# A change to a kernel

A Trainium2 kernel in raw Bass. Each change is traced through the code before it is run; then its result is given, and at the end why.

## The inputs

From the reference program:

~~~python
D_MODEL = 1024
BATCH = 1
SEQ = 1024
DEPTH = 1
D_CONV = D_MODEL // 2
D_ATTN = D_MODEL - D_CONV
D_MIX = D_CONV + D_ATTN
HEAD_DIM = 64
N_HEADS = D_ATTN // HEAD_DIM
CONV_GROUPS = D_CONV // HEAD_DIM
CONV_WIDTH = 3
ROPE_DIM = HEAD_DIM // 4
ROPE_THETA = 500000.0
N_IDX_HEADS = 8
IDX_DIM = 64
TOPK_MAX = 256
Q_BLOCK = 128
EPS = 1e-6
kernel_name = "hybrid_conv_dsa_parallel_heads"
SPLIT_SIZES = [D_CONV, D_CONV, D_CONV, D_CONV,
               D_ATTN, D_ATTN, D_ATTN, D_ATTN,
               N_IDX_HEADS * IDX_DIM, IDX_DIM, N_IDX_HEADS]
D_IN = sum(SPLIT_SIZES)
_drawn_inputs = setup_inputs
def setup_inputs(seed: int = 0) -> dict:
    key = jax.random.key(seed)
    ks = jax.random.split(key, 14)
    f32 = jnp.float32
    x = jax.random.normal(ks[0], (BATCH, SEQ, D_MODEL), f32)
    c = jax.random.normal(ks[1], (BATCH, D_MODEL), f32)
    offsets = jax.random.randint(ks[2], (BATCH, 1), 0, 1024, dtype=jnp.int32)
    positions = (jnp.arange(SEQ, dtype=jnp.int32)[None, :] + offsets).astype(jnp.int32)
    w_ada = jax.random.normal(ks[3], (D_MODEL, 3 * D_MODEL), f32) * (0.5 * D_MODEL ** -0.5)
    b_ada = jax.random.normal(ks[4], (3 * D_MODEL,), f32) * 0.1
    norm_in = 1.0 + 0.05 * jax.random.normal(ks[5], (D_MODEL,), f32)
    w_in = jax.random.normal(ks[6], (D_MODEL, D_IN), f32) * (D_MODEL ** -0.5)
    conv_w = jax.random.normal(ks[7], (CONV_WIDTH, D_CONV), f32) * (CONV_WIDTH ** -0.5)
    conv_b = jax.random.normal(ks[8], (D_CONV,), f32) * 0.02
    gn_conv = 1.0 + 0.05 * jax.random.normal(ks[9], (D_CONV,), f32)
    gn_attn = 1.0 + 0.05 * jax.random.normal(ks[10], (D_ATTN,), f32)
    w_out = jax.random.normal(ks[11], (D_MIX, D_MODEL), f32) * (D_MIX ** -0.5)
    norm_f = 1.0 + 0.05 * jax.random.normal(ks[12], (D_MODEL,), f32)
    return {"x": x, "c": c, "positions": positions, "w_ada": w_ada, "b_ada": b_ada,
            "norm_in": norm_in, "w_in": w_in, "conv_w": conv_w, "conv_b": conv_b,
            "gn_conv": gn_conv, "gn_attn": gn_attn, "w_out": w_out, "norm_f": norm_f}
def setup_inputs(seed=0):
    import zlib
    import numpy as np
    out = dict(_drawn_inputs(seed))
    spreads = {}
    factors = {'conv_b': 8.0, 'gn_conv': 7.071, 'gn_attn': 7.071}
    for name, (base, spread) in spreads.items():
        noise = np.random.default_rng([zlib.crc32(name.encode()), seed]).standard_normal(out[name].shape)
        drawn = base * np.exp(spread * noise) if base else spread * noise
        out[name] = __import__('jax').numpy.asarray(drawn.astype(out[name].dtype))
    for name, factor in factors.items():
        out[name] = (out[name] * factor).astype(out[name].dtype)
    return out
~~~

## The kernel

This version passes the check below. Parts that the changes do not touch are left out, as marked.

~~~python
from contextlib import ExitStack
import numpy as np
import concourse.bass as bass
from concourse import mybir
P = 128
D = 1024
S = 1024
KT = D // P
NB = S // P
HD = 64
NH = 8
NIH = 8
NT = 4
# ... lines 14 to 16 left out
HALF = 512
# ... lines 18 to 36 left out
    for _ in range(3):
# ... lines 38 to 41 left out
UNITS = ([("ik", 0)] + [("iq", t) for t in range(NT)] + [("aq", 0), ("ak", 0)]
         + [("aq", t) for t in range(1, NT)] + [("ak", t) for t in range(1, NT)] + [("av", t) for t in range(NT)]
         + [(s, t) for t in range(NT) for s in ("cc", "cu", "cb", "cz")] + [("az", t) for t in range(NT)])
NU = len(UNITS)
# ... lines 46 to 49 left out
    after = {
        ("iq", 0): [("iwt", 0)],
        ("ak", 0): [("idx", 2)],
        ("aq", 1): [("idx", 3)],
        ("aq", 2): [("idx", 4)],
        ("aq", 3): [("idx", 5)],
# ... lines 56 to 92 left out
def spilled(m):
    return 16 * sum(4 if TURNED[x][1] == 0 else 2 * len(pieces(TURNED[x][1])) for x in range(m % 2, m + 1, 2))
SCORES_IN = {UNIT[u]: (i, 1, 4 if i == 2 else 0)
             for i, u in enumerate((("aq", 1), ("aq", 2), ("aq", 3), ("ak", 1), ("ak", 2), ("ak", 3)), 2)}
GATE_IN = {UNIT[u]: kt for kt, u in zip(range(0, KT, 2), (("cz", 2), ("cc", 3), ("cu", 3), ("cb", 3)))}
# ... lines 98 to 104 left out
STEPS = 12
# ... lines 106 to 108 left out
FIRST_LOGITS = {2: 0, 3: 1, 4: 2, 5: 3, 6: 4, 10: 5, 12: 6, 14: 7}
TMP_AT, OUT_AT = 4, 5
LAST = 2 * STEPS * (NH - 1)
# ... lines 112 to 124 stand in the diff
        for i, x in enumerate(at):
            out.setdefault(2 * STEPS * (h - 1) + x, []).append(NB * h + i)
    return out
LOGITS = places(LOGITS_AT)
# ... lines 129 to 138 stand in the diff
        used = [0]
        def at(name, shape, dt, kb):
            off = base + int(kb * 1024)
            assert off % 32 == 0
            return nc.alloc_sbuf_tensor_at(name, shape, dt, offset=off)
        def sem(name):
            return ctx.enter_context(nc.semaphore(name))
        arena = ctx.enter_context(nc.sbuf_tensor("arena", [P, 207 * 256], F32))
        hH = at("hH", [P, KT, S], F32R, 0)
        hL = at("hL", [P, KT, S], F32R, 32)
        wo = at("wo", [P, KT, D], F32, 32)
        raw = at("raw", [P, NRAW, KT, P], F32, 64)
        wH = at("wH", [P, 2, KT, P], F32R, 76)
        wL = at("wL", [P, 2, KT, P], F32R, 84)
# ... lines 153 to 198 left out
        VV = at("VV", [P, NB, NH, 2 * HD], F32R, 113)
        vfull = at("vfull", [P, NB, NH, 2 * HD], F32, 113)
# ... lines 201 to 208 left out
        yconv = at("yconv", [P, NT, S], F32, 189)
        qs = [at(f"qs{i}", [P, S], F32R, kb) for i, kb in enumerate((145, 157))]
        ks1 = [at(f"ks1_{i}", [P, S], F32R, kb) for i, kb in enumerate((149, 161))]
        ks2 = [at(f"ks2_{i}", [P, S], F32R, kb) for i, kb in enumerate((153, 165))]
        prob = [[at(f"prob0_{b}", [P, (b + 1) * P], F32, kb) for b, kb in enumerate((101, 101.5, 102.5, 104))],
                [at(f"prob1_{b}", [P, (b + 5) * P], F32, kb) for b, kb in enumerate((186, 65.5, 68.5, 72))]]
        phH = at("phH", [P, NPH, HALF], F32R, 80)
        phL = at("phL", [P, 2, HALF], F32R, 86)
        tmp = at("tmp", [P, HALF], F32, 76)
        nmx = at("nmx", [P, NB * NH], F32, 111.75)
        den = at("den", [P, NT, 2, NB], F32, 112.75)
        dsq = at("dsq", [P, 2, NB], F32, 112)
# ... lines 221 to 244 stand in the diff
        s_wa = [sem(f"s_wa{i}") for i in range(4)]
        s_ones = sem("s_ones"); s_csilu = sem("s_csilu"); s_sumsq = sem("s_sumsq")
        s_std = sem("s_std"); s_xn = sem("s_xn")
# ... lines 248 to 253 left out
        s_unit = sem("s_unit"); s_evac = sem("s_evac")
# ... lines 255 to 265 left out
        s_cvp = sem("s_cvp"); s_cvd = sem("s_cvd"); s_cvr = sem("s_cvr"); s_cvn = sem("s_cvn")
        s_pad = sem("s_pad")
        s_wo = sem("s_wo"); s_woH = sem("s_woH"); s_woL = sem("s_woL"); s_woLd = sem("s_woLd")
        s_stack = [sem(f"s_stack{i}") for i in range(2)]
        s_vh = sem("s_vh"); s_vv = sem("s_vv")
        s_lg = sem("s_lg"); s_mx = sem("s_mx"); s_exp = sem("s_exp")
        s_tp = sem("s_tp"); s_ph = sem("s_ph"); s_pl = sem("s_pl"); s_pv = sem("s_pv")
        s_tmp = sem("s_tmp"); s_o = sem("s_o")
        s_dsq = sem("s_dsq"); s_dt = sem("s_dt"); s_dc = sem("s_dc"); s_dout = sem("s_dout"); s_din = sem("s_din")
        s_ysq = sem("s_ysq"); s_yss = sem("s_yss"); s_yln = sem("s_yln"); s_yrs = sem("s_yrs")
        s_yg = sem("s_yg"); s_add = sem("s_add"); s_ya = sem("s_ya")
# ... lines 277 to 282 stand in the diff
        s_finh = [sem("s_finh0"), sem("s_finh1")]
        s_res = sem("s_res"); s_fsq = sem("s_fsq"); s_fv = sem("s_fv"); s_fs = sem("s_fs")
# ... lines 285 to 293 left out
        def rows(h):
            return slice(HD * (h % 2), HD * (h % 2) + HD)
        def chunks(sb):
            return [(j, max(0, j - 4 * sb)) for j in range(4 * sb + 4)]
        CH = [(h, sb, j, c) for h in range(NH) for sb in range(2) for j, c in chunks(sb)]
        CH_AT = {u[:3]: n for n, u in enumerate(CH)}
        def last_chunk(g):
            return CH_AT[(g // 2, g % 2, 4 * (g % 2) + 3)]
        TMPS = {2 * last_chunk(g) + 2 + TMP_AT: g for g in range(2 * NH - 1)}
        OUTS = {2 * last_chunk(g) + 2 + OUT_AT: g for g in range(2 * NH - 1)}
        def prob_of(sb, b):
            return prob[sb][b][:]
        def logit_bank(u):
            n = (u % NB + 1) * P
            if u < 4:
                return ps[:, 4 + u, 0:n]
# ... lines 310 to 315 stand in the diff
            return (1, 7)[half]
        def out_pair(b):
            return (2, 0, 4, 6)[b % 4]
        def cols_of(m):
            return slice(IQ0, S) if TURNED[m][0] == "iq" else slice(0, S)
        def turned_low(engine, waits, m, done):
            waits.wait_ge(s_splH, m + 1)
            c = cols_of(m)
            engine.tensor_tensor(hlL[m % 2][:, c], T[m % 2][:, c], hlH[m % 2][:, c].bitcast(F32), ALU.subtract).then_inc(done, 1)
# ... lines 325 to 329 left out
        def wait_h(waits, kt):
            if kt in H_DVE:
                waits.wait_ge(s_hD, H_DVE.index(kt) + 1)
            else:
                waits.wait_ge(s_hA, kt + 1 - sum(x < kt for x in H_DVE))
        block = ctx.enter_context(nc.Block())
        @block.sync
        def _(sp):
# ... lines 338 to 348 left out
            for kt in range(KT):
                if kt >= 4:
                    sp.wait_ge(s_acc, kt - 3)
                sp.dma_start(wa[kt % 4][:], w_ada[kt, :, 0:2 * D]).then_inc(s_wa[kt % 4], 16)
# ... lines 353 to 385 left out
            for kind, n in SCHEDULE:
# ... lines 387 to 390 left out
                if UNITS[n] == ("iq", 1):
                    for src, dst, ready in ((kiH, iks1, s_kiH), (kiL, iks2, s_kiL)):
                        sp.wait_ge(ready, 1)
                        for o in (0, HD):
                            sp.dma_start(dst[o:o + 8, :].bitcast(F32), src[0:8, :].bitcast(F32)).then_inc(s_kidup, 16)
                            sp.dma_start(dst[o + 8:o + HD, :].bitcast(F32), src[HD:HD + 56, :].bitcast(F32)).then_inc(s_kidup, 16)
# ... lines 397 to 409 left out
                if UNITS[n] == ("az", 1):
                    sp.wait_ge(s_grow, 1)
                    sp.dma_start(dgate.rearrange("(o n) -> o n", o=1), grow[:]).then_inc(s_gout, 16)
            sp.wait_ge(s_cvn, NT)
# ... lines 414 to 416 left out
            def spread_den(t):
                sp.wait_ge(s_dc, t + 1)
                sp.dma_start(dd[t], dT[:]).then_inc(s_dout, 16)
                sp.wait_ge(s_dout, 16 * (t + 1))
                if t:
                    sp.wait_ge(s_add, 2 * t)
# ... lines 423 to 428 stand in the diff
                if h >= 2:
                    sp.wait_ge(s_lg, NB * (h - 1))
                for i, dst in enumerate((qs, ks1, ks2)):
                    for half in range(2):
                        part = half if i == 0 else i - 1
# ... lines 434 to 449 stand in the diff
                sp.wait_ge(s_fin, b + 1)
# ... lines 451 to 457 stand in the diff
                sp.dma_start(a["out"][0, P * (NB - 1):P * NB, cols], oe[:, 1, cols]).then_inc(s_out[1], 16)
            sp.wait_ge(s_out[0], 16 * (NB // 2))
            sp.wait_ge(s_out[1], 16 * (NB // 2 + 1))
        @block.tensor
        def _(pe):
            pe.wait_ge(s_const, 16 * 3)
            pe.wait_ge(s_acc, KT)
            pe.wait_ge(s_ones, 1)
            for j in range(2 * KT):
                mm = pe.matmul(ps[:, 0, j:j + 1], acc[:, P * j:P * j + P], onesF[:], start=(j == 0), stop=True,
                               skip_group_check=True)
            mm.then_inc(s_modp, 1)
            def turn_x(kt, t):
                return pe.transpose(two(2 + 2 * (kt % 3))[:, P * t:P * t + P], xin[:, t, P * kt:P * kt + P], identF[:])
            for t in range(NB):
                pe.wait_ge(s_xn, t + 1)
                for kt in range(3):
                    mm = turn_x(kt, t)
                    if t == NB - 1:
                        mm.then_inc(s_xtp, 1)
            for kt in range(3, KT):
                wait_h(pe, kt - 3)
                for t in range(NB):
                    mm = turn_x(kt, t)
                mm.then_inc(s_xtp, 1)
            def unit(n):
# ... lines 484 to 488 left out
                if n == 1:
                    pe.wait_ge(s_hL, KT)
                b, blocks, first = SCORES_IN.get(n, (0, 0, 0))
                scored = 0
                for half in range(2):
                    out = ps[:, 2 * (n % 2) + half, 0:w]
                    cols = slice(S - w * (2 - half), S - w * (1 - half))
                    for kt in range(KT):
# ... lines 497 to 501 left out
                        mm = pe.matmul(out, wL[:, n % 2, kt, :], hH[:, kt, cols], start=False, stop=(kt == KT - 1))
# ... lines 503 to 505 left out
                        while b and at_step > first and scored * (2 * KT - first) < blocks * NIH * (at_step - first):
                            index_scores(b + scored // NIH, scored % NIH)
                            scored += 1
                mm.then_inc(s_unit, 1)
            def logits(u):
# ... lines 511 to 517 left out
                elif u == 4:
                    pe.wait_ge(s_evac, NU - 1)
                elif 5 <= u < NB:
                    pe.wait_ge(s_exp, (2, 4, 5)[u - 5])
                elif u == NB:
                    pe.wait_ge(s_exp, NB)
                elif u > NB:
                    pe.wait_ge(s_exp, u - 1)
                    if u == NB + 1:
                        pe.wait_ge(s_evac, NU)
                if h >= 2 and h % 2 == 0 and i == 5:
# ... lines 529 to 534 stand in the diff
                    e = min(n, o + HALF)
                    pe.matmul(dst[:, o:e], q, ks1[h % 2][:, o:e], start=True, stop=False)
                    mm = pe.matmul(dst[:, o:e], q, ks2[h % 2][:, o:e], start=False, stop=True)
                mm.then_inc(s_lg, 1)
            def index_scores(i, h):
# ... lines 540 to 550 left out
                for o in range(0, n, HALF):
                    e = min(n, o + HALF)
                    q = iqs[:, h, P * i - IQ0:P * i - IQ0 + P]
                    pe.matmul(dst[:, o:e], q, iks1[:, o:e], start=True, stop=False)
                    mm = pe.matmul(dst[:, o:e], q, iks2[:, o:e], start=False, stop=True)
                mm.then_inc(s_idx, 1)
            for kind, n in SCHEDULE:
                if kind == "unit":
                    unit(n)
                elif kind == "iwt":
                    pe.wait_ge(s_evac, 1)
                    for b in range(NB):
                        mm = pe.transpose(ps[:, 4, NIH * b:NIH * b + NIH], Tik[32:40, P * b:P * b + P], identF[32:40, 32:40])
                    mm.then_inc(s_iwt, 1)
                elif kind == "gate":
                    pe.wait_ge(s_gacc, KT)
                    for half in range(2):
                        mm = pe.matmul(ps[0:1, 6 + half, :], onesF[:], gacc[:, HALF * half:HALF * half + HALF], start=True, stop=True)
                    mm.then_inc(s_gp, 1)
                elif kind == "most":
                    if n == 0:
                        pe.wait_ge(s_need, 1)
                        pe.wait_ge(s_v, NT)
                        pe.transpose(ps[0:NI, 6, 0:P], need, identF[:]).then_inc(s_mt, 1)
                    else:
                        pe.wait_ge(s_mc, 1)
                        pe.transpose(ps[0:1, 6, P:P + NI], count[0:NI, 0:1], identF[0:NI, 0:NI]).then_inc(s_mt, 1)
                elif kind == "vt":
# ... lines 579 to 583 left out
                    for b in range(NB):
                        mm = pe.transpose(two(4 + 2 * (n % 2))[:, P * b:P * b + P], vst[:, n % 2, P * b:P * b + P], identF[:])
                    mm.then_inc(s_vt, 1)
                elif kind == "cn":
# ... lines 588 to 592 left out
                    for half in range(2):
                        mm = pe.matmul(ps[:, 4 + half, :], pairs[:], conv0[:, HALF * half:HALF * half + HALF], start=True, stop=True)
                    mm.then_inc(s_cvp, 1)
            def turn(k):
                h, sb, j, c = CH[k]
                if j == 0:
                    pe.wait_ge(s_exp, NB * h + 4 * sb + 4 if k else NB)
                if k >= 2:
                    pe.wait_ge(s_pl, k - 1)
                for b in range(c, 4):
                    mm = pe.transpose(ps[:, 4 + k % 2, P * b:P * b + P], prob_of(sb, b)[:, P * j:P * j + P], identF[:])
                mm.then_inc(s_tp, 1)
            def values(k):
                h, sb, j, c = CH[k]
                g = 2 * h + sb
                pe.wait_ge(s_pl, k + 1)
                if k == 0:
                    pe.wait_ge(s_vv, NT)
                if j == 0 and g >= 2:
                    pe.wait_ge(s_o, g - 1)
                out = ps[:, 6 + sb, P * c:HALF]
                pe.matmul(out, VV[:, j, h, :], phH[:, k % NPH, P * c:HALF], start=(j == 0), stop=False, skip_group_check=True)
                pe.matmul(out, VV[:, j, h, :], phL[:, k % 2, P * c:HALF], start=False, stop=(j == 4 * sb + 3),
                          skip_group_check=True).then_inc(s_pv, 1)
            def denominators(t):
                pe.wait_ge(s_dsq, t + 1)
                pe.transpose(ps[0:16, 1, 0:P], dsq[:].rearrange("p e b -> p (e b)"), identF[:]).then_inc(s_dt, 1)
            def group_sums(t, half):
# ... lines 621 to 626 stand in the diff
                    pe.wait_ge(s_o, 2 * NH)
                pe.matmul(ps[:, sums_bank(t, half), :], pairs[:], ysq[half][:], start=True, stop=True).then_inc(s_yss, 1)
            def out_step(b, part, half, ct):
                n = Y_AT[(b, part)]
# ... lines 631 to 640 stand in the diff
                        if half:
                            pe.wait_ge(s_add, 2 * NT - 1)
                    elif b == 2:
                        pe.wait_ge(s_pl, len(CH))
                    elif half == 0:
# ... lines 646 to 666 stand in the diff
                        out_step(b, part, half, ct)
            early = 0
            for k in range(len(CH)):
# ... lines 670 to 672 left out
                if k >= PV_LAG:
                    values(k - PV_LAG)
                for u in LOGITS.get(2 * k + 1, ()):
                    logits(u)
                if 2 * k + 1 in DENS_AT:
# ... lines 678 to 683 stand in the diff
                        early += 1
            for k in range(len(CH) - PV_LAG, len(CH)):
                values(k)
            out_part(2, 0)
            group_sums(NT - 1, 1)
            out_part(3, 0)
# ... lines 690 to 696 stand in the diff
            A = nc.scalar.activation
            act.wait_ge(s_const, 16 * 3)
            A(csilu, vec[:, V_C:V_C + KT], ACT.Silu).then_inc(s_csilu, 1)
            def split_high(n):
                act.wait_ge(s_raw[n % NRAW], 16 * (n // NRAW + 1))
                if n >= 2:
                    act.wait_ge(s_unit, n - 1)
                m = P
                A(wH[:, n % 2, :, 0:m], raw[:, n % NRAW, :, 0:m], ACT.Copy).then_inc(s_wH, 1)
# ... lines 706 to 711 left out
            for lo_t, hi_t in X_GROUPS:
# ... lines 713 to 715 left out
                A(rstd[:, lo_t:hi_t], sumsq[:, lo_t:hi_t], ACT.Sqrt, scale=1.0 / D, bias=vec[:, V_EPS:V_EPS + 1]).then_inc(s_std, 1)
            act.wait_ge(s_amp, 1)
            for kt in range(KT):
# ... lines 719 to 723 left out
                A(hH[:, kt, :], xT[:, kt, :], ACT.Copy).then_inc(s_hH, 1)
            split_high(1)
            def evacuate(n):
                sec, t = UNITS[n]
                act.wait_ge(s_unit, n + 1)
                src = two(2 * (n % 2))
                if sec == "ik":
                    A(Tik[:], src, ACT.Copy)
                    A(swapk[0:HD, :], src[HD:P, :], ACT.Copy)
                    A(swapk[HD:P, :], src[0:HD, :], ACT.Copy).then_inc(s_evac, 1)
                elif UNITS[n] in TURN_AT:
# ... lines 735 to 741 left out
                    mm = A(out, halves, ACT.Copy)
                    if t == 0:
                        if sec != "iq":
                            act.wait_ge(s_rot, 2 if sec == "aq" else 3)
                        for g in range(2):
# ... lines 747 to 749 left out
                            mm = A(out, halves[HD - HD * g:P - HD * g], ACT.Copy)
# ... lines 751 to 817 left out
            for kind, n in SCHEDULE[1:]:
# ... lines 819 to 845 left out
                elif kind == "vt":
                    act.wait_ge(s_vt, n + 1)
                    src = two(4 + 2 * (n % 2)).rearrange("p (b g d) -> p b g d", b=NB, g=2)
                    for g in range(2):
                        A(VV[:, :, 2 * n + g, HD * g:HD * g + HD], src[:, :, g, :], ACT.Copy).then_inc(s_vh, 1)
                    for g in range(2):
                        mm = A(vfull[:, :, 2 * n + g, HD - HD * g:2 * HD - HD * g], src[:, :, g, :], ACT.Copy)
                    mm.then_inc(s_v, 1)
# ... lines 854 to 858 left out
            def split_prob(k):
                h, sb, j, c = CH[k]
                act.wait_ge(s_tp, k + 1)
                if k >= NPH:
                    act.wait_ge(s_pv, k - NPH + 1)
                A(phH[:, k % NPH, P * c:HALF], ps[:, 4 + k % 2, P * c:HALF], ACT.Copy).then_inc(s_ph, 1)
            def other_half(g):
                h, sb = g // 2, g % 2
                r, d = rows(h), rows(h + 1)
                act.wait_ge(s_pv, last_chunk(g) + 1)
                if g >= 1:
                    act.wait_ge(s_o, g)
                A(tmp[r, :], ps[d, 6 + sb, :], ACT.Copy).then_inc(s_tmp, 1)
            def pair_cols(t, half):
                return azs[:, t, :] if half is None else azs[:, t, HALF * half:HALF * half + HALF]
# ... lines 874 to 877 left out
            def pair_root(t, half=None):
                act.wait_ge(s_yln, t + (half or 0) + 1)
# ... lines 880 to 903 stand in the diff
                        weights(u)
                    if x in TMPS:
                        other_half(TMPS[x])
                    if x in OUT_HIGH_AT:
                        out_high(OUT_HIGH_AT[x])
                if k == 1:
# ... lines 910 to 916 stand in the diff
                    A(azs[:, NT - 1, :], azs[:, NT - 1, :], ACT.Silu).then_inc(s_az, 1)
                if k == LAST // 2 + 6:
                    pair_log(0)
                if k == LAST // 2 + 7:
# ... lines 921 to 937 stand in the diff
            pair_root(NT - 1, 1)
            def last_block():
                for half in range(2):
                    act.wait_ge(s_resh, half + 1)
                    cols = slice(HALF * half, HALF * half + HALF)
                    A(xe[:, 1, cols], te[:, 1, cols], ACT.Square, accum_out=finh[:, half:half + 1]).then_inc(s_fsq, 1)
                act.wait_ge(s_fv, NB)
                A(finr[:, NB - 1:NB], fin[:, NB - 1:NB], ACT.Sqrt, scale=1.0 / D, bias=vec[:, V_EPS:V_EPS + 1]).then_inc(s_fs, 1)
                act.wait_ge(s_fr, 1)
                act.wait_ge(s_rnh, 2)
# ... lines 948 to 954 stand in the diff
                    continue
                act.wait_ge(s_res, b + 1)
                if b >= 2:
                    act.wait_ge(s_out[b % 2], 16 * (b // 2))
                A(oe[:, b % 2, :], te[:, b % 2, :], ACT.Square, accum_out=fin[:, b:b + 1]).then_inc(s_fsq, 1)
# ... lines 960 to 962 left out
        def _(dve):
# ... lines 964 to 973 left out
            def ada_sum(kt):
# ... lines 975 to 977 left out
                else:
                    dve.wait_ge(s_acc, kt)
                    v.scalar_tensor_tensor(acc[:], wa[kt % 4][:], csilu[:, kt:kt + 1], acc[:], ALU.mult, ALU.add).then_inc(s_acc, 1)
# ... lines 981 to 992 left out
            v.scalar_tensor_tensor(amp, amp, 1.0, vec[:, V_NORM:V_NORM + KT], ALU.add, ALU.mult).then_inc(s_amp, 1)
# ... lines 994 to 1143 left out
            def row_max(u):
                i = u % NB
                dve.wait_ge(s_lg, u + 1)
                src = logit_bank(u)
                v.tensor_tensor_reduce(src, src, bias_of(i), -ATT_SCALE, 3.0e38, ALU.add, ALU.min, nmx[:, u:u + 1]).then_inc(s_mx, 1)
            def low_prob(k):
                h, sb, j, c = CH[k]
                dve.wait_ge(s_ph, k + 1)
                if k >= 2:
                    dve.wait_ge(s_pv, k - 1)
                v.tensor_tensor(phL[:, k % 2, P * c:HALF], ps[:, 4 + k % 2, P * c:HALF],
                                phH[:, k % NPH, P * c:HALF].bitcast(F32), ALU.subtract).then_inc(s_pl, 1)
            def head_out(g):
# ... lines 1157 to 1159 left out
                v.tensor_tensor(ya[r, h // 2, HALF * sb:HALF * sb + HALF], ps[r, 6 + sb, :], tmp[r, :], ALU.add).then_inc(s_o, 1)
            def square_den(t):
                dve.wait_ge(s_exp, 2 * NB * (t + 1))
# ... lines 1163 to 1165 left out
            def keep_den(t):
# ... lines 1167 to 1169 left out
                v.tensor_scalar(dT[:], ps[0:16, 1, 0:P], HD * EPS, None, ALU.mult).then_inc(s_dc, 1)
            def pair_gate(t, half=None):
                dve.wait_ge(s_ysq, 2 * t + (half if half is not None else 1) + 1)
                if t == NT - 1:
                    dve.wait_ge(s_az, 1)
                cols = slice(0, S) if half is None else slice(HALF * half, HALF * half + HALF)
                v.scalar_tensor_tensor(ya[:, t, cols], ya[:, t, cols], vec[:, V_GA + t:V_GA + t + 1], azs[:, t, cols],
                                       ALU.mult, ALU.mult).then_inc(s_yg, 1)
            def pair_add(t, half):
# ... lines 1179 to 1181 left out
                cols = slice(HALF * half, HALF * half + HALF)
                v.tensor_tensor(azs[:, t, cols], ps[:, sums_bank(t, half), :], dden[:, cols], ALU.add).then_inc(s_add, 1)
            def pair_scale(t, half=None):
# ... lines 1185 to 1187 left out
                cols = slice(0, S) if half is None else slice(HALF * half, HALF * half + HALF)
                v.tensor_tensor(ya[:, t, cols], ya[:, t, cols], azs[:, t, cols], ALU.mult).then_inc(s_ya, 1)
            def low_out(ct):
                dve.wait_ge(s_woH, ct + 1)
                v.tensor_tensor(hL[:, ct, :], wo[:, ct, :], wo_high(ct).bitcast(F32), ALU.subtract).then_inc(s_woLd, 1)
            def low_y(b, part):
                dve.wait_ge(s_yH, Y_AT[(b, part)] + 1)
# ... lines 1195 to 1200 stand in the diff
                for x in (2 * k, 2 * k + 1):
                    if x % 2:
# ... lines 1203 to 1211 left out
                    if x in GATE_AT:
                        pair_gate(GATE_AT[x])
                    if x == LAST + 17:
# ... lines 1215 to 1235 stand in the diff
            dve.wait_ge(s_gate, 16)
            dve.wait_ge(s_nf, 16)
            for b in range(NB - 1):
                dve.wait_ge(s_op, b + 1)
                if b >= 2:
                    dve.wait_ge(s_fin, b - 1)
                v.tensor_tensor(te[:, b % 2, :], two(out_pair(b)), gate[:], ALU.mult).then_inc(s_og, 1)
                dve.wait_ge(s_og, b + 1)
# ... lines 1244 to 1250 stand in the diff
                dve.wait_ge(s_fs, b + 1)
                link(v.reciprocal(finr[:, b:b + 1], finr[:, b:b + 1]))
                if b >= 2:
                    dve.wait_ge(s_out[b % 2], 16 * (b // 2))
                v.scalar_tensor_tensor(oe[:, b % 2, :], te[:, b % 2, :], finr[:, b:b + 1], normf[:], ALU.mult, ALU.mult).then_inc(s_fin, 1)
            b = NB - 1
            dve.wait_ge(s_xe[1], 16 * (b // 2 + 1))
            dve.wait_ge(s_fsq, b)
            for half in range(2):
                cols = slice(HALF * half, HALF * half + HALF)
# ... lines 1261 to 1264 left out
                v.tensor_tensor(te[:, 1, cols], ps[:, out_pair(b) + half, :], gate[:, cols], ALU.mult).then_inc(s_teh, 1)
                dve.wait_ge(s_teh, half + 1)
                v.tensor_tensor(te[:, 1, cols], te[:, 1, cols], xe[:, 1, cols], ALU.add).then_inc(s_resh, 1)
# ... lines 1268 to 1270 left out
                v.tensor_tensor(oe[:, 1, cols], te[:, 1, cols], normf[:, cols], ALU.mult).then_inc(s_rnh, 1)
            dve.wait_ge(s_fsq, NB + 1)
            v.tensor_tensor(fin[:, b:b + 1], finh[:, 0:1], finh[:, 1:2], ALU.add).then_inc(s_fv, 1)
# ... lines 1274 to 1277 left out
            v.tensor_scalar(oe[:, 1, 0:HALF], oe[:, 1, 0:HALF], finr[:, b:b + 1], None, ALU.mult).then_inc(s_finh[0], 1)
        @block.gpsimd
        def _(pool):
            g = nc.gpsimd
            def split_low(n):
                pool.wait_ge(s_wH, n + 1)
                g.tensor_tensor(wL[:, n % 2, :, :], raw[:, n % NRAW, :, :], wH[:, n % 2, :, :].bitcast(F32),
                                ALU.subtract).then_inc(s_wL, 1)
            split_low(0)
            split_low(1)
            for kind, n in SCHEDULE:
                if kind == "unit":
# ... lines 1290 to 1295 left out
                    if sec == "cb":
# ... lines 1297 to 1303 left out
                        g.tensor_tensor(conv0[:], conv0[:], conv1[:], ALU.add).then_inc(s_cvy, 1)
                        pool.wait_ge(s_cvt, 3 * t + 3)
                        pool.wait_ge(s_cvy, 2 * t + 1)
                        g.tensor_tensor(conv0[:], conv0[:], conv1[:], ALU.add).then_inc(own_pool, 1)
# ... lines 1308 to 1316 left out
                elif kind == "cn":
# ... lines 1318 to 1324 left out
                    g.tensor_tensor(yconv[:, n, :], yconv[:, n, :], convb[:], ALU.mult).then_inc(s_cvn, 1)
# ... lines 1326 to 1332 left out
                if kind == "vt":
                    for e in range(2):
# ... lines 1335 to 1337 left out
                        mm = g.tensor_tensor(VV[:, :, 2 * n + e, o:o + HD], vfull[:, :, 2 * n + e, o:o + HD],
                                             VV[:, :, 2 * n + e, HD - o:2 * HD - o].bitcast(F32), ALU.subtract)
                    mm.then_inc(s_vv, 1)
            def pair_square(t, half):
                pool.wait_ge(s_o, 4 * t + half + 3)
                if t:
                    pool.wait_ge(s_yss, 2 * t + half - 1)
                z = ya[:, t, HALF * half:HALF * half + HALF]
                g.tensor_tensor(ysq[half][:], z, z, ALU.mult).then_inc(s_ysq, 1)
# ... lines 1347 to 1366 stand in the diff
    import concourse.bacc as bacc
    from concourse.bass_utils import run_bass_kernel_spmd
# ... lines 1369 to 1371 left out
    head = np.arange(NH)[:, None] * HD
    first = np.concatenate([(head + r + np.arange(8)).reshape(-1) for r in (0, 8)])
    rest = (head + ROPE + np.arange(NR)).reshape(-1)
    turned = np.concatenate([first, rest])
    plain = np.arange(NH * HD)
    tiles = np.stack([w_in[:, STARTS[s] + (turned if (s, t) in TURN_AT else plain)[P * t:P * t + P]] for s, t in UNITS[1:]])
    w_ik = np.zeros((D, P), np.float32)
# ... lines 1379 to 1384 left out
    for at, v in ((V_C, c), (V_NORM, norm_in), (V_BSH, b_ada[:D]), (V_BSC, b_ada[D:2 * D]), (V_CW, conv_w),
# ... lines 1386 to 1406 left out
~~~

## The check

Each version is built for the chip and then run in the instruction-level simulator with its race detector on. The run must end, and the outputs must be finite and agree with the reference within bounds. A version can fail by a data race, a semaphore race, a deadlock, NaN or inf, wrong values, a read of memory that it has not written, or a refusal by the build. The simulator fills memory that was never written with NaN and refuses most reads of bytes that still belong to an earlier tile. The race detector takes semaphore waits and drains, with what follows from them, as order. Queue order serves between TensorE's matmuls and transposes, except in the row-tile case below; on another engine it does not order a compute instruction's write after an earlier compute instruction's read, whatever the distance. It also counts as data races, when nothing orders them, two engines on one PSUM bank and 32-partition quadrant, reads included; two matmuls from different row tiles of one tiling mode into one bank and quadrant; and two Pool instructions in which different Q7 cores both read or both write the same 16 partitions, the cores being counted from each operand's start partition. A wait on an engine's compute instruction covers its earlier compute instructions. Most reads of SBUF or PSUM bytes last written under another tensor's name are refused, padding included.

## Change 1, to the kernel above

~~~diff
--- before.py
+++ after.py
@@ -112,13 +112,23 @@
 DSQ_AT = {24 * (2 * t + 1) + (9 if t < NT - 1 else 7): t for t in range(NT)}
 DENS_AT = {24 * (2 * t + 1) + (11 if t < NT - 1 else 9): t for t in range(NT)}
 KEEP_AT = {24 * (2 * t + 1) + (13 if t < NT - 1 else 11): t for t in range(NT)}
-SUMS_AT = {24 * (2 * t + 2) + 11 + 4 * half: (t, half) for t in range(NT - 1) for half in range(2)}
+SUMS_AT = {24 * (2 * t + 2) + 13 + 2 * half: (t, half) for t in range(NT - 1) for half in range(2)}
 SUMS_AT[LAST + 17] = (NT - 1, 0)
 GATE_AT = {24 * (2 * t + 2) + 12: t for t in range(NT - 1)}
-ADD_AT = {24 * (2 * t + 2) + 13 + 4 * half: (t, half) for t in range(NT - 1) for half in range(2)}
+ADD_AT = {24 * (2 * t + 2) + 15 + 2 * half: (t, half) for t in range(NT - 1) for half in range(2)}
 ADD_AT[LAST + 19] = (NT - 1, 0)
-OUT_HIGH_AT = {24 * (2 + ct) + 15: ct for ct in range(4)}
-EARLY_PARTS = {4: 2, 5: 2, 6: 2, 7: 3, 8: 3, 10: 2, 11: 2}
+OUT_HIGH_AT = {15 + 2 * ct: ct for ct in range(4)}
+OUT_HIGH_AT.update({LAST + 15 + 2 * ct: 4 + ct for ct in range(4)})
+OUT_LOW_AT = {LAST + 17 + 2 * ct: 4 + ct for ct in range(4)}
+EARLY_PARTS = {3: 1, 4: 2, 5: 2, 6: 2, 7: 1, 9: 2, 10: 3, 11: 3}
+FILLS = {h: (4 + (h - 1) // 2, (h - 1) % 2) for h in range(1, 7)}
+FILLED = tuple(sorted({b for b, _ in FILLS.values()}))
+FILL_STEPS = (2, 3, 4, 5)
+FILL_BANK = 3
+FILL_GATE_AT = {24 * h + 12: h for h in FILLS}
+FILL_ADD_AT = {24 * h + 13: FILLS[h][0] for h in FILLS if FILLS[h][1]}
+FILL_HIGH_AT = {24 * h - 4: FILLS[h][0] for h in FILLS if FILLS[h][1] == 0}
+FILL_LOW_AT = {24 * h - 2: FILLS[h][0] for h in FILLS if FILLS[h][1] == 0}
 def places(at):
     out = {}
     for h in range(1, NH):
@@ -129,10 +139,8 @@
 MAXES = places(MAX_AT)
 EXPS = places(EXP_AT)
 Y_SLOTS = 4
-Y_ORDER = [(b, 0) for b in range(4)] + [(b, 1) for b in range(4)] + [(b, part) for b in range(4, NB) for part in range(2)]
+Y_ORDER = [(b, 0) for b in range(4)] + [(b, 1) for b in range(4)] + [(b, part) for b in range(4, NB) for part in range(b in FILLED, 2)]
 Y_AT = {y: n for n, y in enumerate(Y_ORDER)}
-LATE_OUT = (4, 5, 6, 7)
-LATE_DVE = (5, 7)
 def build(nc, a):
     with ExitStack() as ctx:
         base = 16512
@@ -221,24 +229,30 @@
         dden = at("dden", [P, S], F32, 106)
         dT = at("dT", [16, P], F32, 188.5)
         ya = at("ya", [P, NT, S], F32, 16)
-        woB = at("woB", [P, 4, D], F32R, 64)
+        woB = at("woB", [P, 4, D], F32R, 145)
+        yfH = at("yfH", [P, NT, P], F32R, 48)
+        yfL = at("yfL", [P, NT, P], F32R, 50)
+        part0 = at("part0", [P, D], F32, 52)
+        xf = at("xf", [P, D], F32, 56)
+        gatef = at("gatef", [P, D], F32, 60)
         ysq = [at(f"ysq{i}", [P, HALF], F32, kb) for i, kb in enumerate((90, 205))]
         gw = at("gw", [P, 2, D], F32, 101.25)
         gacc = at("gacc", [P, D], F32, 178)
         grow = at("grow", [1, D], F32, 174)
         gate = at("gate", [P, D], F32, 106)
-        yH = [at(f"yH{i}", [P, KT, P], F32R, kb) for i, kb in enumerate((145, 153, 161, 113))]
-        yL = [at(f"yL{i}", [P, KT, P], F32R, kb) for i, kb in enumerate((149, 157, 165, 117))]
+        yH = [at(f"yH{i}", [P, KT, P], F32R, kb) for i, kb in enumerate((161, 113, 121, 129))]
+        yL = [at(f"yL{i}", [P, KT, P], F32R, kb) for i, kb in enumerate((165, 117, 125, 133))]
         normf = at("normf", [P, D], F32, 101)
-        xe = at("xe", [P, 2, D], F32, 121)
-        oe = at("oe", [P, 2, D], F32, 129)
-        te = at("te", [P, 2, D], F32, 137)
+        xe = at("xe", [P, 2, D], F32, 64)
+        oe = at("oe", [P, 2, D], F32, 72)
+        te = at("te", [P, 2, D], F32, 80)
         ps = ctx.enter_context(nc.psum_tensor("ps", [P, 8, HALF], F32))
         def two(b):
             return ps[:, b:b + 2, :].rearrange("p b n -> p (b n)")
         diq = nc.dram_tensor("turned_iq", [2, NIH, ROPE, S - IQ0], F32).ap()
         dgate = nc.dram_tensor("gate_row", [D], F32).ap()
         dd = nc.dram_tensor("den_rows", [NT, 16, P], F32).ap()
+        dpart = nc.dram_tensor("part_rows", [len(FILLED), P, D], F32).ap()
         dqk = nc.dram_tensor("qk_halves", [2, 2, NH, HD, S], F32).ap()
         s_const = sem("s_const"); s_pos = sem("s_pos")
         s_x = [sem(f"s_x{t}") for t in range(NB)]
@@ -277,6 +291,8 @@
         s_gw = [sem(f"s_gw{i}") for i in range(2)]
         s_gacc = sem("s_gacc"); s_gp = sem("s_gp"); s_grow = sem("s_grow"); s_gout = sem("s_gout")
         s_gate = sem("s_gate"); s_nf = sem("s_nf"); s_bg = sem("s_bg")
+        s_gf = sem("s_gf"); s_xf = sem("s_xf"); s_fH = sem("s_fH"); s_fL = sem("s_fL")
+        s_fill = sem("s_fill"); s_fm = sem("s_fm"); s_f0 = sem("s_f0"); s_fst = sem("s_fst"); s_wo2 = sem("s_wo2")
         s_yH = sem("s_yH"); s_yL = sem("s_yL"); s_op = sem("s_op"); s_og = sem("s_og")
         s_xe = [sem("s_xe0"), sem("s_xe1")]
         s_oph = sem("s_oph"); s_teh = sem("s_teh"); s_resh = sem("s_resh"); s_rnh = sem("s_rnh"); s_fr = sem("s_fr")
@@ -310,6 +326,8 @@
             return two((2, 4, 6, 2)[u - 4] if u < NB else 2 - 2 * (u % 2))[:, 0:n]
         def wo_high(ct):
             return hH[:, ct, :] if ct < 4 else woB[:, ct - 4, :]
+        def fill_count(h):
+            return sum(x < h for x in FILLS)
         def sums_bank(t, half):
             if t < NT - 1:
                 return (3, 1)[half]
@@ -423,6 +441,12 @@
                 for e in range(2):
                     sp.dma_start(dden[HD * e:HD * e + HD, :],
                                  dd[t, NB * e:NB * e + NB, :].rearrange("(o b) n -> o (b n)", o=1).broadcast_to([HD, S])).then_inc(s_din, 16)
+            def store_part(n):
+                sp.wait_ge(s_f0, n + 1)
+                sp.dma_start(dpart[n], part0[:]).then_inc(s_fst, 16)
+            def load_x(b):
+                src = dpart[FILLED.index(b)] if b in FILLED else a["x"][0, P * b:P * b + P, :]
+                sp.dma_start(xe[:, b % 2, :], src).then_inc(s_xe[b % 2], 16)
             for h in range(NH):
                 if h == 2:
                     sp.wait_ge(s_unit, NU)
@@ -434,16 +458,27 @@
                         sp.dma_start(dst[h % 2][HD * half:HD * half + HD, :].bitcast(F32),
                                      dqk[min(i, 1), part, h, :, :]).then_inc(s_stack[h % 2], 16)
                 if h == 2:
-                    for ct in range(KT):
+                    for ct in range(NT):
                         sp.dma_start(wo[:, ct, :], a["w_out"][P * ct:P * ct + P, :]).then_inc(s_wo, 16)
+                    sp.wait_ge(s_gout, 16)
+                    sp.dma_start(gatef[:], dgate.rearrange("(o n) -> o n", o=1).broadcast_to([P, D])).then_inc(s_gf, 16)
                 if h >= 3 and h % 2:
-                    spread_den((h - 3) // 2)
+                    n = (h - 3) // 2
+                    if n:
+                        store_part(n - 1)
+                    sp.dma_start(xf[:], a["x"][0, P * FILLED[n]:P * FILLED[n] + P, :]).then_inc(s_xf, 16)
+                    spread_den(n)
+            store_part(len(FILLED) - 1)
+            sp.wait_ge(s_fst, 16 * len(FILLED))
+            for ct in range(NT, KT):
+                sp.dma_start(wo[:, ct, :], a["w_out"][P * ct:P * ct + P, :]).then_inc(s_wo2, 16)
             sp.wait_ge(s_tp, last_chunk(2 * NH - 2) + 1)
             sp.dma_start(normf[:], a["norm_f"].rearrange("(o n) -> o n", o=1).broadcast_to([P, D])).then_inc(s_nf, 16)
             spread_den(NT - 1)
-            sp.wait_ge(s_pv, CH_AT[(NH - 1, 1, 3)] + 1)
+            sp.wait_ge(s_tp, len(CH))
+            sp.wait_ge(s_o, 2 * NH)
             for b in range(2):
-                sp.dma_start(xe[:, b, :], a["x"][0, P * b:P * b + P, :]).then_inc(s_xe[b], 16)
+                load_x(b)
             sp.wait_ge(s_add, 2 * NT)
             sp.dma_start(gate[:], dgate.rearrange("(o n) -> o n", o=1).broadcast_to([P, D])).then_inc(s_gate, 16)
             for b in range(NB - 1):
@@ -451,7 +486,7 @@
                 sp.dma_start(a["out"][0, P * b:P * b + P, :], oe[:, b % 2, :]).then_inc(s_out[b % 2], 16)
                 if b + 2 < NB:
                     sp.wait_ge(s_res, b + 1)
-                    sp.dma_start(xe[:, b % 2, :], a["x"][0, P * (b + 2):P * (b + 3), :]).then_inc(s_xe[b % 2], 16)
+                    load_x(b + 2)
             for half in range(2):
                 sp.wait_ge(s_finh[half], 1)
                 cols = slice(HALF * half, HALF * half + HALF)
@@ -529,6 +564,8 @@
                     pe.wait_ge(s_dc, h // 2)
                 if h >= 3 and h % 2 == 1 and i in (4, 5):
                     pe.wait_ge(s_add, h - 3 + i - 3)
+                if h >= 1 and h - 1 in FILLS and i == 4:
+                    pe.wait_ge(s_fm, fill_count(h))
                 dst = logit_bank(u)
                 q = qs[h % 2][:, P * i:P * i + P]
                 for o in range(0, n, HALF):
@@ -621,6 +658,7 @@
                 pe.wait_ge(s_ysq, 2 * t + half + 1)
                 if t < NT - 1:
                     pe.wait_ge(s_exp, NB * (2 * t + 2) + 7 + half)
+                    pe.wait_ge(s_fm, fill_count(2 * t + 3))
                 elif half == 0:
                     pe.wait_ge(s_dc, NT)
                 else:
@@ -631,10 +669,11 @@
                 if half == 0 and ct == NT * part:
                     pe.wait_ge(s_yH, n + 1)
                     pe.wait_ge(s_yL, n + 1)
-                if part == 0 and ct == 0:
-                    if b >= 4:
-                        pe.wait_ge(s_og, b - 3)
-                    elif b == 0:
+                first = NT if b in FILLED else 0
+                if b >= 4 and ct == first:
+                    pe.wait_ge(s_og, b - 3)
+                if b < 4 and ct == 0:
+                    if b == 0:
                         pe.wait_ge(s_exp, NB * NH - 1)
                     elif b == 1:
                         pe.wait_ge(s_exp, NB * NH)
@@ -646,21 +685,35 @@
                         pe.wait_ge(s_o, 2 * NH - 1)
                     else:
                         pe.wait_ge(s_add, 2 * NT)
-                if b == 0 and half == 0:
+                if b == 0 and half == 0 and ct >= NT:
                     pe.wait_ge(s_woH, ct + 1)
-                    if ct in LATE_DVE:
-                        pe.wait_ge(s_woLd, LATE_DVE.index(ct) + 1)
-                    else:
-                        pe.wait_ge(s_woL, ct + 1 - sum(x < ct for x in LATE_DVE))
+                    pe.wait_ge(s_woLd, ct - NT + 1)
                 out = ps[:, out_pair(b) + half, :]
                 cols = slice(HALF * half, HALF * half + HALF)
-                pe.matmul(out, yH[b % 4][:, ct, :], wo_high(ct)[:, cols], start=(ct == 0), stop=False)
+                pe.matmul(out, yH[b % 4][:, ct, :], wo_high(ct)[:, cols], start=(ct == first), stop=False)
                 pe.matmul(out, yH[b % 4][:, ct, :], hL[:, ct, cols], start=False, stop=False)
                 mm = pe.matmul(out, yL[b % 4][:, ct, :], wo_high(ct)[:, cols], start=False, stop=(ct == KT - 1))
                 if half == 1 and ct == KT - 1:
                     mm.then_inc(s_op, 1)
                 elif b == NB - 1 and ct == KT - 1:
                     mm.then_inc(s_oph, 1)
+            def fill_step(h, ct):
+                b, half = FILLS[h]
+                n = FILLED.index(b)
+                if ct == 0:
+                    pe.wait_ge(s_fH, n + 1)
+                    pe.wait_ge(s_fL, n + 1)
+                    pe.wait_ge(s_exp, NB * h + 7)
+                if h == 1:
+                    pe.wait_ge(s_woH, ct + 1)
+                    pe.wait_ge(s_woL, ct + 1)
+                out = ps[:, FILL_BANK, :]
+                cols = slice(HALF * half, HALF * half + HALF)
+                pe.matmul(out, yfH[:, ct, :], wo_high(ct)[:, cols], start=(ct == 0), stop=False)
+                pe.matmul(out, yfH[:, ct, :], hL[:, ct, cols], start=False, stop=False)
+                mm = pe.matmul(out, yfL[:, ct, :], wo_high(ct)[:, cols], start=False, stop=(ct == NT - 1))
+                if ct == NT - 1:
+                    mm.then_inc(s_fill, 1)
             def out_part(b, part):
                 for half in range(2):
                     for ct in range(NT * part, NT * part + NT):
@@ -678,6 +731,8 @@
                     denominators(DENS_AT[2 * k + 1])
                 if 2 * k + 1 in SUMS_AT:
                     group_sums(*SUMS_AT[2 * k + 1])
+                if k // STEPS in FILLS and k % STEPS in FILL_STEPS:
+                    fill_step(k // STEPS, FILL_STEPS.index(k % STEPS))
                 if k >= LAST // 2:
                     for _ in range(EARLY_PARTS.get(k % STEPS, 0)):
                         out_step(early // 8, 0, early // 4 % 2, early % 4)
@@ -690,7 +745,8 @@
             for b in range(4):
                 out_part(b, 1)
             for b in range(4, NB):
-                out_part(b, 0)
+                if b not in FILLED:
+                    out_part(b, 0)
                 out_part(b, 1)
         @block.scalar
         def _(act):
@@ -880,24 +936,34 @@
                 z = pair_cols(t, half)
                 A(z, z, ACT.Exp, scale=-0.5).then_inc(s_yrs, 1)
             def out_high(ct):
-                act.wait_ge(s_wo, 16 * KT)
-                if ct == LATE_OUT[0]:
-                    act.wait_ge(s_tp, len(CH))
-                if ct == LATE_OUT[-1]:
-                    act.wait_ge(s_o, 2 * NH)
+                if ct < NT:
+                    act.wait_ge(s_wo, 16 * (ct + 1))
+                else:
+                    act.wait_ge(s_wo2, 16 * (ct - NT + 1))
+                    act.wait_ge(s_lg, NB * NH)
                 A(wo_high(ct), wo[:, ct, :], ACT.Copy).then_inc(s_woH, 1)
             def high(b, part):
-                if b >= Y_SLOTS and part == 0:
+                if b >= Y_SLOTS:
                     act.wait_ge(s_op, b - Y_SLOTS + 1)
-                elif part == 0 and b < 3:
+                elif part == 0 and b == 0:
                     act.wait_ge(s_lg, NB * NH)
                 elif part == 0:
-                    act.wait_ge(s_pv, CH_AT[(NH - 1, 1, 1)] + 1)
+                    act.wait_ge(s_pv, CH_AT[(NH - 1, 1, 2 * b - 1)] + 1)
                 if part:
                     act.wait_ge(s_ya, NT if b < 4 else NT + 1)
                 A(yH[b % Y_SLOTS][:, NT * part:NT * part + NT, :], (yconv, ya)[part][:, :, P * b:P * b + P], ACT.Copy).then_inc(s_yH, 1)
+            def fill_high(b):
+                n = FILLED.index(b)
+                if n == 0:
+                    act.wait_ge(s_cvn, NT)
+                    act.wait_ge(s_unit, NU)
+                else:
+                    act.wait_ge(s_fill, 2 * n)
+                A(yfH[:], yconv[:, :, P * b:P * b + P], ACT.Copy).then_inc(s_fH, 1)
             for k in range(len(CH)):
                 for x in (2 * k, 2 * k + 1):
+                    if x in FILL_HIGH_AT:
+                        fill_high(FILL_HIGH_AT[x])
                     if x % 2:
                         split_prob(k)
                     for u in EXPS.get(x, ()):
@@ -910,7 +976,7 @@
                     evacuate(NU - 1)
                 if k == LAST // 2 + 3:
                     high(0, 0)
-                if k == LAST // 2 + 4:
+                if k == LAST // 2 + 7:
                     high(1, 0)
                 if k == LAST // 2 + 5:
                     act.wait_ge(s_evac, NU)
@@ -921,17 +987,15 @@
                     pair_log(1)
                 if k == LAST // 2 + 8:
                     pair_log(2)
-                if k == LAST // 2 + 9:
+                if k == LAST // 2 + 10:
                     high(2, 0)
-                    high(3, 0)
                 if k == LAST // 2 + 10:
                     pair_log(NT - 1, 0)
+            high(3, 0)
             other_half(2 * NH - 1)
             for t in range(NT - 1):
                 pair_root(t)
             pair_root(NT - 1, 0)
-            for ct in LATE_OUT:
-                out_high(ct)
             for b in range(4):
                 high(b, 1)
             pair_log(NT - 1, 1)
@@ -948,7 +1012,8 @@
                 A(oe[:, 1, HALF:D], oe[:, 1, HALF:D], ACT.Copy, scale=finr[:, NB - 1:NB]).then_inc(s_finh[1], 1)
             for b in range(NB):
                 if b + 4 < NB:
-                    high(b + 4, 0)
+                    if b + 4 not in FILLED:
+                        high(b + 4, 0)
                     high(b + 4, 1)
                 if b == NB - 1:
                     last_block()
@@ -1195,6 +1260,23 @@
                 k = slice(NT * part, NT * part + NT)
                 v.tensor_tensor(yL[b % Y_SLOTS][:, k, :], (yconv, ya)[part][:, :, P * b:P * b + P],
                                 yH[b % Y_SLOTS][:, k, :].bitcast(F32), ALU.subtract).then_inc(s_yL, 1)
+            def fill_gate(h):
+                b, half = FILLS[h]
+                n = FILLED.index(b)
+                dve.wait_ge(s_gf, 16)
+                dve.wait_ge(s_fill, 2 * n + half + 1)
+                if half == 0 and n:
+                    dve.wait_ge(s_fst, 16 * n)
+                cols = slice(HALF * half, HALF * half + HALF)
+                v.tensor_tensor(part0[:, cols], ps[:, FILL_BANK, :], gatef[:, cols], ALU.mult).then_inc(s_fm, 1)
+            def fill_add(b):
+                n = FILLED.index(b)
+                dve.wait_ge(s_fm, 2 * n + 2)
+                dve.wait_ge(s_xf, 16 * (n + 1))
+                v.tensor_tensor(part0[:], part0[:], xf[:], ALU.add).then_inc(s_f0, 1)
+            def fill_low(b):
+                dve.wait_ge(s_fH, FILLED.index(b) + 1)
+                v.tensor_tensor(yfL[:], yconv[:, :, P * b:P * b + P], yfH[:].bitcast(F32), ALU.subtract).then_inc(s_fL, 1)
             for u in range(NB):
                 row_max(u)
             for k in range(len(CH)):
@@ -1215,21 +1297,27 @@
                         pair_gate(NT - 1, 0)
                     if x in ADD_AT:
                         pair_add(*ADD_AT[x])
+                    if x in FILL_GATE_AT:
+                        fill_gate(FILL_GATE_AT[x])
+                    if x in FILL_ADD_AT:
+                        fill_add(FILL_ADD_AT[x])
+                    if x in FILL_LOW_AT:
+                        fill_low(FILL_LOW_AT[x])
+                    if x in OUT_LOW_AT:
+                        low_out(OUT_LOW_AT[x])
                 if k == LAST // 2 + 3:
                     low_y(0, 0)
-                if k == LAST // 2 + 5:
+                if k == LAST // 2 + 8:
                     low_y(1, 0)
-                if k == LAST // 2 + 10:
+                if k == LAST // 2 + 11:
                     low_y(2, 0)
-                    low_y(3, 0)
             head_out(2 * NH - 1)
+            low_y(3, 0)
+            pair_gate(NT - 1, 1)
             for t in range(NT - 1):
                 pair_scale(t)
             pair_scale(NT - 1, 0)
-            pair_gate(NT - 1, 1)
-            low_out(5)
             pair_add(NT - 1, 1)
-            low_out(7)
             for b in range(4):
                 low_y(b, 1)
             pair_scale(NT - 1, 1)
@@ -1244,7 +1332,8 @@
                 dve.wait_ge(s_xe[b % 2], 16 * (b // 2 + 1))
                 v.tensor_tensor(te[:, b % 2, :], te[:, b % 2, :], xe[:, b % 2, :], ALU.add).then_inc(s_res, 1)
                 if b + 4 < NB:
-                    low_y(b + 4, 0)
+                    if b + 4 not in FILLED:
+                        low_y(b + 4, 0)
                     low_y(b + 4, 1)
                 dve.wait_ge(s_fsq, b + 1)
                 v.tensor_scalar(fin[:, b:b + 1], fin[:, b:b + 1], 1.0 / D, EPS, ALU.mult, ALU.add).then_inc(s_fv, 1)
@@ -1347,20 +1436,11 @@
             def out_low(ct):
                 pool.wait_ge(s_woH, ct + 1)
                 g.tensor_tensor(hL[:, ct, :], wo[:, ct, :], wo_high(ct).bitcast(F32), ALU.subtract).then_inc(s_woL, 1)
-            pair_square(0, 0)
-            pair_square(0, 1)
-            out_low(0)
-            pair_square(1, 0)
-            out_low(1)
-            pair_square(1, 1)
-            out_low(2)
-            pair_square(2, 0)
-            out_low(3)
-            pair_square(2, 1)
-            pair_square(NT - 1, 0)
-            pair_square(NT - 1, 1)
-            out_low(4)
-            out_low(6)
+            for ct in range(NT):
+                out_low(ct)
+            for t in range(NT):
+                pair_square(t, 0)
+                pair_square(t, 1)
 INPUTS = ("x", "positions", "w_ada", "w_out", "norm_f", "b_gate", "w_ik", "w_units", "vecs", "ident_f",
           "pairs")
 def kernel(x, c, positions, w_ada, b_ada, norm_in, w_in, conv_w, conv_b, gn_conv, gn_attn, w_out, norm_f):
~~~

### Trace

1. The hunks, in order.
- Schedule tables: `SUMS_AT` and `ADD_AT` shift. `OUT_HIGH_AT` becomes x = 15, 17, 19, 21 for ct 0..3 and 183, 185, 187, 189 for ct 4..7. `OUT_LOW_AT`, `EARLY_PARTS` and the FILL tables are new or changed.
- `Y_ORDER` drops part 0 of blocks 4, 5, 6.
- Buffers: `woB` to 145..161 KB, `yfH` 48, `yfL` 50, `part0` 52, `xf` 56, `gatef` 60, `yH`/`yL` to 161/165 and 113..137, `xe` 64, `oe` 72, `te` 80, and DRAM `dpart`.
- New semaphores, `s_wo2` among them, and `fill_count`.
- SP: `store_part`, `load_x`, four `wo` loads on `s_wo`, `gatef`, `xf`, four later `wo` loads on `s_wo2`.
- PE: waits on `s_fm`, `fill_step` in bank 3, `out_step` with `first`.
- ACT: `out_high` with a wait per ct, `high`, `fill_high`.
- DVE: `fill_gate`, `fill_add`, `fill_low`, `low_out`.
- Pool: four `out_low`, then all squares.

2. Tables. FILLS = {1:(4,0), 2:(4,1), 3:(5,0), 4:(5,1), 5:(6,0), 6:(6,1)}. Fill matmuls run at k = 12h+2..12h+5, gates at x = 24h+12, adds at x = 61, 109, 157, highs at x = 20, 68, 116, lows at 22, 70, 118. `EARLY_PARTS` sums to 16, which is blocks 0 and 1, part 0.

3. Bytes 48..64 KB. They were `hL[:,4..7]`. `fill_high(4)` waits `s_unit >= NU`, so the projection's reads are over. `gatef` and `xf` are loaded after SP's `s_unit` wait. `part0` is written after `s_fill`, which lies behind every unit on PE. The later `wo` rows 4..7 go in after `s_f0 >= 3` and `sp.wait_ge(s_fst, 16 * len(FILLED))`. `s_f0` 3 follows `s_fm` 6, which follows `s_fill` 6. All readers are covered.

4. Can `part0` or `xf` be overwritten early? `fill_gate(3)` waits `s_fst` 16 and `fill_gate(5)` waits 32. The second `xf` load follows `store_part(0)`, whose wait `s_f0 >= 1` follows the first `xf` read. `s_xf` therefore has one load in flight at a time, and `s_fst` likewise one store. Closed.

5. Moved buffers. `woB` (145..161) overlays `qs0`, `ks1_0`, `ks2_0` and `qs1`; its writer waits `act.wait_ge(s_lg, NB * NH)`. `yH[0]` and `yL[0]` overlay `ks1_1` and `ks2_1` under the same count. `yH[1]`/`yL[1]` overlay VV rows j = 0, 1, and `high(1,0)` waits for chunk (7,1,1). Block 2 uses j = 2, 3 and waits for chunk 3; block 3 uses j = 4, 5 and waits for chunk 5. Closed.

6. `xe` at 64..72 overlays `prob1`; SP waits `s_tp` 96 and `s_o` 16 before the loads. `oe` overlays `prob1_3` and `tmp`, and its first write follows `s_res`, which follows `s_xe`. `te` overlays `phH` and `phL`, and its first write follows `s_op >= 1`, behind the last `values`. Closed.

7. Bank 3 in fills. For h = 1, PE waits `s_exp >= 15`, past the exp of i = 6, the last logits in banks 2 and 3. The next head's i = 4 logits wait `s_fm` at `fill_count(2)` = 1. Sums in bank 3 wait `fill_count(2t+3)`, for example 2 at t = 0. Bank order holds. Whether a logit step stands ahead of its fill depends on `LOGITS_AT`, which is left out.

8. `s_wo`, the writers. At h = 2 SP issues, with no wait between them:
`for ct in range(NT): sp.dma_start(wo[:, ct, :], ...).then_inc(s_wo, 16)`.
Four DMAs are in flight on one semaphore, total 64. Before, the only reader's wait was `act.wait_ge(s_wo, 16 * KT)`, the full total of eight loads, which has one meaning. Now the wait is `act.wait_ge(s_wo, 16 * (ct + 1))`: 16 for row 0, 32 for row 1, 48 for row 2, 64 for row 3.
Does 16 mean that row 0 landed? The Trainium skill's DMA page says that up to 16 engines each add one as their share lands, that completion is not FIFO per issuing engine, and that with two DMAs in flight on one semaphore a later one's early increments can fill the count of an earlier one. So 16 may be, say, 10 from row 0 and 6 from row 1. Nothing else orders row 0 before `A(wo_high(0), wo[:, 0, :], ACT.Copy)`: ACT waits only this count, and neither `s_gf` nor any other later semaphore stands before it. The suspicion does not close.

9. The same form at the end: rows 4..7 are issued back to back on `s_wo2`, and ACT waits `16 * (ct - NT + 1)`. Its other wait, `s_lg >= 64`, says nothing about the loads. Again 16, 32 and 48 can be met by different increments; only 64 is firm.

10. Contrast with the other streams: `s_wa` has four semaphores for four slots, `s_x` one per tile, `s_xe` one per parity. `s_dout` is waited before the next use. The `s_wo` prefix waits are a new pattern here.

11. Progress. `s_wo` is issued once `s_lg >= 8`, `s_unit` NU and the gate row's predecessors are met, all before PE's chunk loop or early in it. `store_part(0)` at h = 5 needs x = 61, and `spread_den(1)` needs x = 85, while head 6's stacks are first needed about x = 120. `store_part(1)` needs x = 109. `high(2,0)` at k = 94 waits for `s_pv` of chunk 91, which PE reaches without it. No cycle shows in the printed lines.

12. Values. Filled blocks get `te = psum*gate + (x + gate*conv part)`, equal to the whole sum. `first = NT` starts their group with `start`. The order of `s_yH` is (4,1), (5,1), (6,1), (7,0), (7,1), as in `Y_ORDER`. On Pool, `out_low(0..3)` waits `s_woH`, raised by ACT at x = 15..21, and fills at h = 1 wait `s_woL`. Block 4's conv part is ready through `s_cvn`. Closed.

13. Weighing. The arithmetic, overlays and banks close as far as printed. The one fault is the prefix wait on a semaphore shared by DMAs in flight, met first at `out_high(0)`, x = 15, and again on `s_wo2`. It holds on every schedule in which the four loads overlap, and nothing keeps them apart. Its kind is a wait that different increments can meet. The unread byte range would be a data race as its consequence, but the ambiguous wait comes first. The forecast is a semaphore race on `s_wo`.

Verdict before the run: it fails with a semaphore race (chance of passing: 13 in 100).

### Result

The version failed with a semaphore race.

~~~text
SemaphoreRace: Activation (I-4856) waits for semaphore $173 s_wo >= 16, which can be met by SP (I-405) (incremented it to 16) and also by SP (I-408) (incremented it to 64): on hardware the wait may pass after either.
~~~

## Trying a fix

Step 8 found this: Activation's `s_wo >= 16` is `out_high(0)`, and I-405 and I-408 are SP's first and last `wo` loads. Step 9 names the same slip on `s_wo2`. Both waits need the full four-load total; that adds no semaphore.

~~~diff
--- before.py
+++ after.py
@@ -938,7 +938,7 @@
             def out_high(ct):
                 if ct < NT:
-                    act.wait_ge(s_wo, 16 * (ct + 1))
+                    act.wait_ge(s_wo, 16 * NT)
                 else:
-                    act.wait_ge(s_wo2, 16 * (ct - NT + 1))
+                    act.wait_ge(s_wo2, 16 * (KT - NT))
                     act.wait_ge(s_lg, NB * NH)
                 A(wo_high(ct), wo[:, ct, :], ACT.Copy).then_inc(s_woH, 1)
~~~

Each wait now asks for 64, which only all four loads together can supply, so no other set of increments meets it. SP issues each group of four without an ACT step in between, so the larger count closes no cycle. The remaining risk is a fault hidden so far, likely a logit step standing ahead of the fill or sum it waits for, since `LOGITS_AT` is left out. A pass is more likely than not. Chance of passing: 77 in 100.

The patched version passed the check.

The run confirms that the wait for the four-load total removes the race on `s_wo`, and no other fault showed in the simulator; the patched version was not run on a chip. The patch cures the fault. It gives up the start of row 0's copy while later rows load. The `s_wo2` line was not tested alone. The forecast's doubt about `LOGITS_AT` was a marked guess at a left-out line.

## Why change 1 failed

By the message and the Trainium skill's DMA page, loads in flight on one semaphore can fill each other's count; only their total shows landed data. Before the change the wait was that total, `16 * KT`.

The fault could give wrong values on a chip: `A(wo_high(ct), wo[:, ct, :], ACT.Copy)` could read a row not fully landed and take old `hL` bytes as weights. Not run.

The trace in hindsight. The forecast was right, and step 8 decided it. Step 9 named the same form on `s_wo2`; the patched version no longer has it, since that wait is now `16 * (KT - NT)`. Step 7 left the order of logits and fill to the unprinted `LOGITS_AT`, and step 11's "PE reaches without it" rests on the unprinted `PV_LAG`. The pass of the patched version settles both doubts for the simulator, along with the overlays in steps 3, 5 and 6.

To carry over. When a change turns one wait for a semaphore's full total into per-piece waits, check whether the DMAs that raise it can be in flight together, that is, whether nothing orders a later one after the earlier one's completion or after the wait itself. If so, a count short of the total does not identify landed data; the total of all in flight, or a semaphore for each DMA, does.
